# A change to a kernel

A Trainium2 kernel in Tile for eight cores. Each change is traced through the code before it is run; then its result is given, and at the end why.

## The inputs

From the reference program:

~~~python
D_MODEL = 1024
BATCH = 1
SEQ = 1024
DEPTH = 2
N_A = DEPTH // 2
N_B = DEPTH - N_A
HEAD_DIM = 64
N_MAIN_HEADS = 12
D_MAIN = N_MAIN_HEADS * HEAD_DIM
N_MEM_HEADS = 4
D_MEMH = N_MEM_HEADS * HEAD_DIM
D_MIX = D_MAIN + D_MEMH
MEM_LEN = 256
D_DECAY_LORA = 64
D_AAA_LORA = 64
D_GATE_LORA = 160
D_SHIFT = 3 * D_MAIN + D_DECAY_LORA + D_AAA_LORA + D_GATE_LORA
D_IN_A = D_SHIFT + D_MEMH
D_IN_B = 2 * D_MAIN + D_MEMH
D_KV = 2 * D_MAIN + N_MAIN_HEADS
D_FF = 256 * (-(-8 * D_MODEL // (3 * 256)))
BLOCK_Q = 128
RMS_EPS = 1e-6
GN_EPS = 64e-5
ATTN_SCALE = HEAD_DIM ** -0.5
NEG_INF = -1e30
kernel_name = "rwkv7_fox_yoco_memory_hybrid"
_drawn_inputs = setup_float32
def setup_float32(seed: int = 0) -> dict:
    key = jax.random.key(0)
    ks = iter(jax.random.split(key, 40))
    f32 = jnp.float32
    def nrm(shape, scale):
        return jax.random.normal(next(ks), shape, f32) * scale
    def gain(shape):
        return 1.0 + nrm(shape, 0.02)
    d = D_MODEL
    return {
        "x": nrm((BATCH, SEQ, d), 1.0),
        "mem": nrm((BATCH, MEM_LEN, d), 1.0),
        "mix_norm": gain((DEPTH, d)),
        "w_out": nrm((DEPTH, D_MIX, d), 0.5 * D_MIX ** -0.5),
        "mem_norm": gain((DEPTH, d)),
        "w_mem_kv": nrm((DEPTH, d, 2 * D_MEMH), d ** -0.5),
        "mem_q_gain": gain((DEPTH, HEAD_DIM)),
        "mem_k_gain": gain((DEPTH, HEAD_DIM)),
        "ffn_norm": gain((DEPTH, d)),
        "w_gate_up": nrm((DEPTH, d, 2 * D_FF), d ** -0.5),
        "w_down": nrm((DEPTH, D_FF, d), 0.5 * D_FF ** -0.5),
        "a_w_in": nrm((N_A, d, D_IN_A), d ** -0.5),
        "a_mu": jax.random.uniform(next(ks), (N_A, D_SHIFT), f32),
        "a_w0": nrm((N_A, D_MAIN), 0.5),
        "a_w_up": nrm((N_A, D_DECAY_LORA, D_MAIN), 0.1),
        "a_a0": nrm((N_A, D_MAIN), 0.5),
        "a_a_up": nrm((N_A, D_AAA_LORA, D_MAIN), 0.5 * D_AAA_LORA ** -0.5),
        "a_g_up": nrm((N_A, D_GATE_LORA, D_MAIN), D_GATE_LORA ** -0.5),
        "a_k_k": 0.85 + nrm((N_A, D_MAIN), 0.05),
        "a_k_a": 1.0 + nrm((N_A, D_MAIN), 0.05),
        "a_r_k": nrm((N_A, N_MAIN_HEADS, HEAD_DIM), 0.1),
        "a_lnx_g": gain((N_A, D_MAIN)),
        "a_lnx_b": nrm((N_A, D_MAIN), 0.02),
        "kv_norm": gain((d,)),
        "w_kv": nrm((d, D_KV), d ** -0.5),
        "b_f": 2.0 + nrm((N_MAIN_HEADS,), 0.5),
        "k_gain": gain((HEAD_DIM,)),
        "b_w_in": nrm((N_B, d, D_IN_B), d ** -0.5),
        "b_q_gain": gain((N_B, HEAD_DIM)),
    }
def setup_float32(seed=0):
    import zlib
    import numpy as np
    out = dict(_drawn_inputs(seed))
    spreads = {}
    factors = {'mix_norm': 5.516,
     'mem_norm': 27.988,
     'mem_q_gain': 27.265,
     'mem_k_gain': 28.731,
     'ffn_norm': 20.93,
     'a_k_k': 64.0,
     'a_k_a': 3.89,
     'a_lnx_g': 64.0,
     'a_lnx_b': 64.0,
     'kv_norm': 50.464,
     'k_gain': 155.452,
     'b_q_gain': 51.049,
     'a_w0': 2.811,
     'a_w_up': 3.545,
     'b_f': 9.479}
    for name, (base, spread) in spreads.items():
        noise = np.random.default_rng([zlib.crc32(name.encode()), seed]).standard_normal(out[name].shape)
        drawn = base * np.exp(spread * noise) if base else spread * noise
        out[name] = __import__('jax').numpy.asarray(drawn.astype(out[name].dtype))
    for name, factor in factors.items():
        out[name] = (out[name] * factor).astype(out[name].dtype)
    return out
def setup_inputs():
    return {k: jnp.asarray(v).astype(jnp.bfloat16) for k, v in setup_float32(0).items()}
~~~

## The kernel

This version passes the check below. Parts that the changes do not touch are left out, as marked.

~~~python
import numpy as np
import ml_dtypes
import concourse.bass as bass
from concourse import mybir
from concourse.kernels.custom_comms.mesh import tile_mesh_einops_device
# ... lines 6 to 11 stand in the diff
AX = mybir.AxisListType
RG = [list(range(8))]
CDEC = float(np.exp(-0.5))
# ... lines 15 to 18 left out
def _consts():
    p = np.arange(128)
    s, t = p[:, None], p[None, :]
    blk64 = (s // 64) == (t // 64)
    blk32 = (s // 32) == (t // 32)
    blk16 = (s // 16) == (t // 16)
    m = {}
# ... lines 26 to 44 stand in the diff
    V, A, T, G = nc.vector, nc.scalar, nc.tensor, nc.gpsimd
    C = _consts()
    ins = {k: v[tuple(slice(None) for _ in v.shape)] for k, v in ins.items()}
    pid = nc.sync.partition_id()
    off = (pid // 2) * 192 + (pid % 2) * 64
    headA = (pid // 2) * 3 + (pid % 2)
    out = outs[0]
    def mm(o, l, r, start=True, stop=True):
        return T.matmul(o, l, r, start=start, stop=stop)
    def r32(t):
        return t.bitcast(F32)
    flip = [0]
    def evac(o, i):
        flip[0] ^= 1
        if flip[0]:
            V.tensor_copy(o, i)
        else:
            A.copy(o, i)
    with tc.sbuf_pool(name="per", bufs=1) as per:
        ld = nc.sync.dma_start
        xo = per.tile([128, 1024], BF, name="xo")
        ld(out=xo[:], in_=ins["x"][0, bass.ds(pid * 128, 128), :])
        def const(name, dt, pool=None):
            a = C[name]
            t = (pool or per).tile(list(a.shape), dt, name="c_" + name)
            src = nc.inline_tensor(a, name="k_" + name)
            ld(out=t[:], in_=src[:])
# ... lines 72 to 115 stand in the diff
                o_ = 192 * (c // 2) + 64 * (c % 2)
                lo = 64 * (c % 2)
                ld(out=wout[lo:128, c, :], in_=ins["w_out"][l, o_ + lo:o_ + 128, :])
            ld(out=wout[:, 8:10, :], in_=ins["w_out"][l, 768:1024, :].rearrange("(k p) c -> p k c", p=128))
        def load_ffn(l, wgu, wdn):
            src = ins["w_gate_up"][l].rearrange("(k p) c -> p k c", p=128)
# ... lines 122 to 125 left out
        cb = per.tile([128, 3], F32, name="cb")
        for i, val in enumerate((1e-6, 8 * float(np.log(2.0)), 64e-5 * VS * VS)):
            V.memset(cb[:, i:i + 1], val)
        def rsq(o, i, scale, eps=0):
# ... lines 130 to 156 stand in the diff
            tile_mesh_einops_device(tc, dst, src, rearrange=pat, replica_groups=RG)
        def hrhs(k, half, kt_n=4):
# ... lines 159 to 237 stand in the diff
                for j in range(2):
                    mm(p[:], memT[:, j, :], wout[:, 8 + j, cs], j == 0, False)
                for c in (0, 2, 4, 6, 1, 3, 5, 7):
# ... lines 241 to 247 stand in the diff
                for ct in range(3):
                    w = widths[ct]
                    pg = ps.tile([128, 512], F32, tag="p", name="pg")
                    pu = ps.tile([128, 512], F32, tag="p", name="pu")
                    for k in range(8):
                        mm(v3(pg[:w]), wgu[:, k, 128 * ct:128 * ct + w], hrhs(k, half), k == 0, k == 7)
                    for k in range(8):
                        mm(v3(pu[:w]), wgu[:, k, 352 + 128 * ct:352 + 128 * ct + w], hrhs(k, half), k == 0, k == 7)
                    th = sb.tile([128, 512], F32, tag="th", name="th")
                    A.activation(th[:w], pg[:w], ACT.Tanh, scale=0.5)
                    sg = sb.tile([128, 512], F32, tag="sg", name="sg")
                    V.scalar_tensor_tensor(sg[:w], th[:w], 1.0, pg[:w], OP.add, OP.mult)
                    V.scalar_tensor_tensor(act[:w, ct, 4 * half:4 * half + 4, :], v3(sg[:w]), 0.5 * FS, v3(pu[:w]), OP.mult, OP.mult)
            for nh in range(2):
                cs = slice(512 * nh, 512 * nh + 512)
                for tt in range(8):
                    p = ps.tile([128, 512], F32, tag="p", name="pd")
                    for ct in range(3):
                        w = widths[ct]
                        mm(p[:], act[:w, ct, tt, :], wdn[:w, ct, cs], ct == 0, ct == 2)
                    evac(part[:, tt, cs], p[:])
            for nh in range(2):
                cs = slice(512 * nh, 512 * nh + 512)
                alltoall(recv[:, :, cs], part[:, :, cs])
            for nh in range(2):
                cs = slice(512 * nh, 512 * nh + 512)
                p = ps.tile([128, 512], F32, tag="p", name="pr")
# ... lines 275 to 347 stand in the diff
                    t1 = sb.tile([128, 128], F32, tag="t1", name="t1")
                    A.activation(t1[:w], p[:w, 1:129], ACT.Copy, scale=om[:w])
                    us = sb.tile([128, 128], F32, tag="us", name="us")
                    V.scalar_tensor_tensor(us[:w], p[:w, 0:128], mu[:w], t1[:w], OP.mult, OP.add)
                    if ct == 0:
                        A.activation(lor[0:64, 0, :], us[0:64], ACT.Tanh)
                        V.tensor_copy(lor[64:128, 0, :], us[64:128])
                    else:
                        th = sb.tile([128, 128], F32, tag="t1", name="thl")
# ... lines 357 to 372 stand in the diff
            Btok = la.tile([128, 8, 128], F16, name="Btok")
            Ktok = la.tile([128, 8, 128], F16, name="Ktok")
            Vtok = la.tile([128, 8, 128], F16, name="Vtok")
# ... lines 376 to 380 left out
            V.tensor_scalar(om3[:], P("mu_r", 0, 3), -1.0, 1.0, OP.mult, OP.add)
            mu_v16 = lap.tile([128, 2], F32, name="mu_v16")
            V.tensor_scalar(mu_v16[:, 0:1], P("mu_v"), VS, None, OP.mult)
            V.tensor_scalar(mu_v16[:, 1:2], om3[:, 2:3], VS, None, OP.mult)
            hw0 = lap.tile([128, 2], F32, name="hw0")
            V.tensor_scalar(hw0[:, 0:1], P("a_w0"), 0.5, None, OP.mult)
            V.tensor_scalar(hw0[:, 1:2], P("a_a0"), 0.5, None, OP.mult)
            kah = lap.tile([128, 2], F32, name="kah")
            V.tensor_scalar(kah[:, 0:1], P("a_k_a"), 0.5, None, OP.mult)
# ... lines 390 to 396 stand in the diff
                        for k in range(8):
                            mm(v3(p[:, 512 * half:512 * half + 512]), wrkv[:, k, i, :], hrhs(k, half), k == 0, k == 7)
# ... lines 399 to 410 left out
                    p = ps.tile([128, 1024], F32, tag="pp", name="plo")
# ... lines 412 to 431 left out
                pn = ps.tile([128, 1024], F32, tag="pp", name="pn")
# ... lines 433 to 440 left out
                V.scalar_tensor_tensor(kk[:], ks[:], P("a_k_k"), kinv[:], OP.mult, OP.mult)
                mk = sb.tile([128, 1024], F16, name="mk")
# ... lines 443 to 471 left out
                pb = ps.tile([128, 1024], F32, tag="pp", name="pb")
# ... lines 473 to 480 left out
                for src, kind in ((k16, 0), (bp, 1), (kp, 2), (vs, 3)):
                    pt = ps.tile([128, 1024], F32, tag="pp", name="ptk")
                    for q in range(8):
                        mm(pt[:, 128 * q:128 * q + 128], src[:, 128 * q:128 * q + 128], ident[:])
                    if kind == 0:
                        for h in range(2):
                            o_ = X[:, 8 * h:8 * h + 8, 0:64]
                            i_ = pt[:].rearrange("p (q h d) -> p q h d", q=8, h=2)[:, :, h, :]
                            evac(o_, i_)
# ... lines 490 to 495 stand in the diff
            wout = wA.tile([128, 10, 1024], BF, name="wout")
            wgu = wA.tile([128, 8, 704], BF, name="wgu")
            wdn = wA.tile([128, 3, 1024], BF, name="wdn")
            load_wout(0, wout)
            load_ffn(0, wgu, wdn)
            U4 = gath[:].rearrange("p r k t -> p (r k t)").rearrange("p (u f t) -> p u f t", u=16, f=4)
# ... lines 502 to 506 left out
            S = la.tile([128, 16, 64], F16, name="S")
# ... lines 508 to 510 left out
            with tc.psum_pool(name="ps2", bufs=6) as ps, tc.psum_pool(name="psy", bufs=1) as psyp:
                s2C = tc.sbuf_pool(name="s2", bufs=1, side="right")
                sb = s2C.__enter__()
                NL = sb.tile([128, 16, 128], F16, name="NL")
# ... lines 515 to 523 left out
                for pg in range(2):
                    for h in range(2):
                        hs = slice(64 * h, 64 * h + 64)
                        q = ps.tile([128, 4, 128], F32, tag="p", name="pL")
                        for i in range(4):
# ... lines 529 to 545 stand in the diff
                        q = ps.tile([128, 4, 128], F32, tag="p", name="pI")
                        if acc is not None:
                            mm(q[:], ident[:], acc[b][:], True, False)
# ... lines 549 to 650 left out
                yr = sb.tile([128, 1024], F32, name="yr")
                for half in range(2):
                    hs = slice(512 * half, 512 * half + 512)
                    q = ps.tile([128, 512], F32, tag="p", name="pMu")
                    mm(q[:], on64[:], ys[:, hs])
                    V.tensor_tensor(yc[:, hs], r32(ys[:, hs]), q[:], OP.subtract)
# ... lines 657 to 668 stand in the diff
            part = lb.tile([128, 8, 1024], F16, name="part")
            recv = lb.tile([128, 8, 1024], F16, name="recv")
# ... lines 671 to 678 stand in the diff
                wb_s = ins["b_w_in"][0].rearrange("(k p) c -> p k c", p=128)
                ld(out=wst[:, :, 0:128], in_=wkv_s[:, :, bass.ds(off, 128)])
                ld(out=wst[:, :, 128:256], in_=wkv_s[:, :, bass.ds(off + 768, 128)])
                ld(out=wst[:, :, 256:258], in_=wkv_s[:, :, bass.ds(headA + 1536, 2)])
                ld(out=wst[:, :, 258:386], in_=wb_s[:, :, bass.ds(off + 768, 128)])
                ld(out=wst[:, :, 386:514], in_=wb_s[:, :, bass.ds(off, 128)])
                ld(out=wst[:, :, 514:770], in_=wb_s[:, :, 1536:1792])
                ld(out=bfv[:], in_=ins["b_f"].unsqueeze(1)[bass.ds(headA, 2), :])
# ... lines 687 to 698 stand in the diff
            gs = lb.tile([128, 8, 128], F16, name="gs")
            causal = const("causal", BF)
            idb = lb.tile([128, 128], BF, name="idb")
            V.tensor_copy(idb[:], ident[:])
            CS = 64.0
            for h in range(2):
                oh = 64 - 64 * h
# ... lines 706 to 712 stand in the diff
                        mm(v3(pf[:, 512 * half:512 * half + 512]), wB[:, k, 256:258], hrhs(k, half), k == 0, k == 7)
                ft = lambda nm, dt=F32: sb.tile([2, 1024], dt, name=nm)
# ... lines 715 to 738 left out
                    p = ps.tile([128, 1024], F32, tag="pp", name="pkq")
# ... lines 740 to 744 left out
                    pn = ps.tile([128, 1024], F32, tag="pp", name="pnb")
# ... lines 746 to 753 left out
                for tp in range(4):
                    p = ps.tile([128, 2, 512], F32, tag="pp", name="pvg")
                    for i in range(2):
# ... lines 757 to 759 left out
                        for k in range(8):
                            mm(p[:, i, 128:256], gath[:, tt, k, :], wB[:, k, 258:386], k == 0, k == 7)
                    V.tensor_copy(Vt[:, 2 * tp:2 * tp + 2, :], p[:, :, 0:128])
# ... lines 763 to 768 stand in the diff
                    om = sb.tile([128, 128], F16, tag="om", name="om")
                    for h in range(2):
                        s = ps.tile([128, 1024], F32, tag="s", name="sc")
# ... lines 772 to 777 left out
                        mx = sb.tile([128, 1], F32, tag="mx", name="mx")
                        V.tensor_reduce(mx[:], s[:, :nk], AX.X, OP.max)
                        nm = sb.tile([128, 1], F32, tag="nm", name="nm")
                        V.tensor_scalar(nm[:], mx[:], -0.125, None, OP.mult)
                        pr = sb.tile([128, 1024], F16, tag="pr", name="pr")
                        sm = sb.tile([128, 1], F32, tag="sm", name="sm")
                        A.activation(pr[:, :nk], s[:, :nk], ACT.Exp, bias=nm[:], scale=0.125, accum_out=sm[:])
                        ri = sb.tile([128, 1], F32, tag="ri", name="ri")
                        V.reciprocal(ri[:], sm[:])
                        pT = sb.tile([128, 8, 128], F16, tag="pT", name="pT")
                        for k0 in range(0, qb + 1, 4):
                            k1 = min(qb + 1, k0 + 4)
                            q = ps.tile([128, 4, 128], F32, tag="pt", name="ptq")
# ... lines 791 to 793 left out
                        po = ps.tile([128, 64], F32, tag="po", name="po")
                        for kb in range(qb + 1):
                            mm(po[:], pT[:, kb, :], Vt[:, kb, 64 * h:64 * h + 64], kb == 0, kb == qb)
                        hs = slice(64 * h, 64 * h + 64)
                        V.scalar_tensor_tensor(om[:, hs], po[:], ri[:], gs[:, qb, hs], OP.mult, OP.mult)
                    q = ps.tile([128, 128], F32, tag="po", name="pmt")
                    mm(q[:], om[:], ident[:])
# ... lines 801 to 812 stand in the diff
~~~

## The check

Each version is built for the chip and then run in the instruction-level simulator with its race detector on. The run must end, and the outputs must be finite and agree with the reference within bounds. A version can fail by a data race, a semaphore race, a deadlock, NaN or inf, wrong values, a read of memory that it has not written, or a refusal by the build. The simulator fills memory that was never written with NaN and refuses most reads of bytes that still belong to an earlier tile. Tile gives a tile its slot at its first write; tiles of one tag take their slots in the order in which the code first writes them, while other ready work may be reordered; a deadlock over slots is found when the kernel is built. The race detector takes semaphore waits and drains, with what follows from them, as order. Queue order serves between TensorE's matmuls and transposes, except in the row-tile case below; on another engine it does not order a compute instruction's write after an earlier compute instruction's read, whatever the distance. It also counts as data races, when nothing orders them, two engines on one PSUM bank and 32-partition quadrant, reads included; two matmuls from different row tiles of one tiling mode into one bank and quadrant; and two Pool instructions in which different Q7 cores both read or both write the same 16 partitions, the cores being counted from each operand's start partition. A wait on an engine's compute instruction covers its earlier compute instructions. Most reads of SBUF or PSUM bytes last written under another tensor's name are refused, padding included.

## Change 1, to the kernel above

~~~diff
--- before.py
+++ after.py
@@ -6,6 +6,7 @@
 F32 = mybir.dt.float32
 F32R = mybir.dt.float32r
 F16 = mybir.dt.float16
+I32 = mybir.dt.int32
 BF = mybir.dt.bfloat16
 ACT = mybir.ActivationFunctionType
 OP = mybir.AluOpType
@@ -26,19 +27,12 @@
     m["ident"] = (s == t).astype(np.float16)
     su = (blk64 & (s < t)).astype(np.float32)
     iu = (blk64 & (s <= t)).astype(np.float32)
-    m["mask4"] = np.stack([-su, iu, -su, iu], 1).astype(np.float32)
+    m["mask4"] = np.stack([-su, iu, -su, iu], 1).astype(np.float16)
     sl = (blk64 & (s > t)).astype(np.float32)
-    m["masklow"] = np.repeat((-sl)[:, None, :], 4, 1).astype(np.float32)
-    rep = lambda a: np.repeat(a[:, None, :], 4, 1).astype(np.float16)
-    m["m16"] = rep(blk16)
-    m["m32"] = rep(blk32 & ~blk16)
-    m["m64"] = rep(blk64 & ~blk32)
+    m["mm4"] = np.stack([-sl, blk16, blk32 & ~blk16, blk64 & ~blk32], 1).astype(np.float16)
     m["ones"] = blk64.astype(np.float32)
     m["id64"] = (np.arange(64)[None, :] == (p % 64)[:, None]).astype(np.float32)
     m["causal"] = np.where(t <= s, 0.0, -1e30).astype(ml_dtypes.bfloat16)
-    sc = np.ones((128, 1024), np.float32)
-    sc[:, ::64] = 0.0
-    m["scan"] = sc
     return m
 def kernel(tc, ins, outs):
     nc = tc.nc
@@ -72,44 +66,59 @@
             return t
         ident = const("ident", F16)
         prow = per.tile([128, 128], BF, name="prow")
+        prowA = per.tile([11, 128], BF, name="prowA")
+        V.memset(prowA[:], 0.0)
         V.memset(prow[:], 0.0)
         R = {}
+        RA = {}
         row = [0]
+        ld(out=prowA[0:8, :], in_=ins["mix_norm"][0:1].rearrange("l (k p) -> (l k) p", p=128))
+        xp = per.tile([1, 1024], BF, name="xp")
+        ld(out=xp[:], in_=ins["x"][0, bass.ds((pid * 128 + 1023) % 1024, 1), :])
+        ld(out=prowA[8:10, :], in_=ins["a_mu"][:, 2304:2560].rearrange("o (k p) -> (o k) p", p=128))
+        ld(out=prowA[10:11, 0:32], in_=ins["a_mu"][:, 2560:2592])
+        RA.update(mix0=0, mu_l=8, mu_l2=10)
+        flag = per.tile([1, 1], F32, name="flag")
+        fsrc = nc.inline_tensor(np.array([[0.0]] + [[1.0]] * 7, np.float32), name="k_flag")
+        ld(out=flag[:], in_=fsrc[bass.ds(pid, 1), :])
         def prm(name, ap, n):
             ld(out=prow[row[0]:row[0] + n, :ap.shape[-1]], in_=ap)
             R[name] = row[0]
             row[0] += n
-        for nm in ("mix_norm", "mem_norm", "ffn_norm"):
-            prm(nm, ins[nm].rearrange("l (k p) -> (l k) p", p=128), 16)
-        prm("kv_norm", ins["kv_norm"].rearrange("(k p) -> k p", p=128), 8)
-        prm("mu_l", ins["a_mu"][:, 2304:2560].rearrange("o (k p) -> (o k) p", p=128), 2)
-        prm("mu_l2", ins["a_mu"][:, 2560:2592], 1)
-        for i, nm in enumerate(("mu_r", "mu_k", "mu_v")):
-            prm(nm, ins["a_mu"][:, bass.ds(off + 768 * i, 128)], 1)
-        for nm in ("a_w0", "a_a0", "a_k_k", "a_k_a", "a_lnx_g", "a_lnx_b"):
-            prm(nm, ins[nm][:, bass.ds(off, 128)], 1)
-        prm("a_r_k", ins["a_r_k"].rearrange("o h d -> o (h d)")[:, bass.ds(off, 128)], 1)
-        for nm, src in (("mq0", ins["mem_q_gain"][0:1, :]), ("mq1", ins["mem_q_gain"][1:2, :]),
-                        ("mk0", ins["mem_k_gain"][0:1, :]), ("mk1", ins["mem_k_gain"][1:2, :]),
-                        ("kg", ins["k_gain"].unsqueeze(0)), ("qg", ins["b_q_gain"][0:1, :])):
-            ld(out=prow[row[0]:row[0] + 1, 0:64], in_=src)
-            ld(out=prow[row[0]:row[0] + 1, 64:128], in_=src)
-            R[nm] = row[0]
-            row[0] += 1
-        flag = per.tile([1, 1], F32, name="flag")
-        fsrc = nc.inline_tensor(np.array([[0.0]] + [[1.0]] * 7, np.float32), name="k_flag")
-        ld(out=flag[:], in_=fsrc[bass.ds(pid, 1), :])
+        def prm2(name, ap, n):
+            ld(out=prow[row[0]:row[0] + n, :].rearrange("r (a c) -> r a c", a=2),
+               in_=ap.unsqueeze(1).to_broadcast([n, 2, 64]))
+            R[name] = row[0]
+            row[0] += n
+        def load_params():
+            prm("mem_l", ins["mem_norm"].rearrange("l (k p) -> (l k) p", p=128)[bass.ds((pid // 4) * 8, 8), :], 8)
+            prm2("mkl", ins["mem_k_gain"][bass.ds(pid // 4, 1), :], 1)
+            prm2("mq", ins["mem_q_gain"], 2)
+            prm("mu_r", ins["a_mu"][:, 0:2304].rearrange("o (i c) -> (o i) c", i=3)[:, bass.ds(off, 128)], 3)
+            R["mu_k"], R["mu_v"] = R["mu_r"] + 1, R["mu_r"] + 2
+            for nm in ("a_w0", "a_a0", "a_k_k", "a_k_a", "a_lnx_g", "a_lnx_b"):
+                prm(nm, ins[nm][:, bass.ds(off, 128)], 1)
+            prm("a_r_k", ins["a_r_k"].rearrange("o h d -> o (h d)")[:, bass.ds(off, 128)], 1)
+            prm("mix_norm", ins["mix_norm"].rearrange("l (k p) -> (l k) p", p=128), 16)
+            prm("ffn_norm", ins["ffn_norm"].rearrange("l (k p) -> (l k) p", p=128), 16)
+            prm("kv_norm", ins["kv_norm"].rearrange("(k p) -> k p", p=128), 8)
+            prm2("kg", ins["k_gain"].unsqueeze(0), 1)
+            prm2("qg", ins["b_q_gain"][0:1, :], 1)
         w_in = ins["a_w_in"][0].rearrange("(k p) c -> p k c", p=128)
         gath = per.tile([128, 8, 8, 128], F16, name="gath")
         hTo = per.tile([128, 8, 128], F16, name="hTo")
         xm = per.tile([128, 1024], F32, name="xm")
+        ssm = per.tile([128, 2], F32, name="ssm")
         memT = per.tile([128, 2, 128], F16, name="memT")
         mixr = per.tile([128, 8, 128], F16, name="mixr")
         mainT = per.tile([128, 8, 128], F16, name="mainT")
-        kmT = [per.tile([128, 2, 256], F32R, name=f"kmT{l}") for l in range(2)]
-        vm = [per.tile([128, 2, 256], F16, name=f"vm{l}") for l in range(2)]
+        kall = per.tile([128, 8, 256], F32R, name="kall")
+        vall = per.tile([128, 8, 2, 64], F16, name="vall")
         prm32 = per.tile([128, 128], F32, name="prm32")
+        prmA = per.tile([128, 11], F32, name="prmA")
         def P(name, k=0, n=1):
+            if name in RA:
+                return prmA[:, RA[name] + k:RA[name] + k + n]
             return prm32[:, R[name] + k:R[name] + k + n]
         def load_wout(l, wout):
             for c in range(8):
@@ -130,27 +139,37 @@
             n = o.shape[0]
             A.activation(o, i, ACT.Ln, scale=scale, bias=cb[:n, eps:eps + 1])
             A.activation(o, o, ACT.Exp, scale=-0.5)
-        def rstd_of(sb, src, junk, np_=128):
-            ss = sb.tile([128, 1], F32, tag="ss", name="ss")
-            A.activation(junk, src, ACT.Square, accum_out=ss[:np_])
-            rs = sb.tile([128, 1], F32, tag="rs", name="rs")
-            rsq(rs[:np_], ss[:np_], 1.0 / 1024)
-            return rs
-        def norm_T(sb, ps, src, dst, gain):
+        def newton(sb, x, w, n=128):
+            y = sb.tile([128, w], F32, tag="nwy", name="nwy")[:n]
+            t = sb.tile([128, w], F32, tag="nwt", name="nwt")[:n]
+            V.tensor_scalar(t.bitcast(I32), x.bitcast(I32), 1, -1, OP.logical_shift_right, OP.bitwise_xor)
+            V.tensor_scalar(y.bitcast(I32), t.bitcast(I32), 0x5f3759df + 1, None, OP.add)
+            for c_ in (3.0, 12.0):
+                if w == 1:
+                    V.scalar_tensor_tensor(t, y, x, y, OP.mult, OP.mult)
+                else:
+                    V.tensor_tensor(t, y, y, OP.mult)
+                    V.tensor_tensor(t, t, x, OP.mult)
+                V.scalar_tensor_tensor(y, t, c_, y, OP.subtract, OP.mult)
+            return y
+        def sumsq(sb, src, ss, n=128):
             junk = sb.tile([128, 1024], F16, tag="junk", name="junk")
-            rs = rstd_of(sb, src, junk[:])
+            A.activation(junk[:n, :src.shape[-1]], src, ACT.Square, accum_out=ss)
+        def norm_T(sb, ps, src, ss, dst, gain):
+            x_ = sb.tile([128, 1], F32, tag="nwx", name="nwx")
+            V.tensor_scalar(x_[:], ss[:, 0:1], ss[:, 1:2], 1024e-6, OP.add, OP.add)
+            y = newton(sb, x_[:], 1)
             xn = sb.tile([128, 1024], F16, tag="xn", name="xn")
-            V.tensor_scalar(xn[:], src, rs[:], None, OP.mult)
             for hf in range(2):
+                V.tensor_scalar(xn[:, 512 * hf:512 * hf + 512], src[:, 512 * hf:512 * hf + 512], y, 2.0, OP.mult, OP.mult)
                 p = ps.tile([128, 4, 128], F32, tag="p", name="pT")
                 for k in range(4):
                     mm(p[:, k, :], xn[:, 128 * (4 * hf + k):128 * (4 * hf + k + 1)], ident[:])
                 d = dst[:, 4 * hf:4 * hf + 4, :]
                 if gain is None:
-                    evac(d, p[:])
+                    (A.copy if hf else V.tensor_copy)(d, p[:])
                 else:
                     V.tensor_tensor(d, p[:], gain[:, 4 * hf:4 * hf + 4].unsqueeze(2).to_broadcast([128, 4, 128]), OP.mult)
-            return rs, xn
         def gather(dst, src, pat):
             tile_mesh_einops_device(tc, dst, src, repeat=pat, replica_groups=RG)
         def alltoall(dst, src, pat="R p S c -> S p R c"):
@@ -159,79 +178,78 @@
             return gath[:, 4 * half:4 * half + 4, k, :]
         def v3(ap):
             return ap.rearrange("p (a b) -> p a b", b=128)
-        def head_rs(sb, src4, n):
-            sq = sb.tile([128, n, 64], F32, tag="hsq", name="hsq")
-            A.activation(sq[:], src4, ACT.Square)
-            ss = sb.tile([128, n], F32, tag="hss", name="hss")
-            V.tensor_reduce(ss[:], sq[:], AX.X, OP.add)
-            rs = sb.tile([128, n], F32, tag="hrs", name="hrs")
-            rsq(rs[:], ss[:], 1.0 / 64)
-            return rs
-        def mem_kv(sb, ps, wm, memn, l):
+        def head_scale(sb, ps, src, gain, dst):
+            sq = sb.tile([128, 256], F32R, tag="hsq", name="hsq")
+            A.activation(sq[:], src, ACT.Square)
+            pn = ps.tile([128, 256], F32, tag="m", name="pmn")
+            mm(pn[:], c_ones[:], sq[:])
+            rs = sb.tile([128, 256], F32, tag="hrs", name="hrs")
+            rsq(rs[:], pn[:], 1.0 / 64)
+            V.scalar_tensor_tensor(dst, src, gain, rs[:], OP.mult, OP.mult)
+        def mem_kv(sb, ps, memx, wmk, wmv):
+            ss = sb.tile([128, 2], F32, tag="mss", name="mss")
             for mt in range(2):
-                hm = sb.tile([128, 8, 128], F16, tag="hm", name="hm")
+                sumsq(sb, memx[:, mt, :], ss[:, mt:mt + 1])
+            V.tensor_scalar(ss[:], ss[:], 1024e-6, None, OP.add)
+            y = newton(sb, ss[:], 2)
+            hm = sb.tile([128, 8, 256], F16, tag="hm", name="hm")
+            memn = sb.tile([128, 2, 1024], F16, tag="memn", name="memn")
+            for mt in range(2):
+                V.tensor_scalar(memn[:, mt, :], memx[:, mt, :], y[:, mt:mt + 1], 2.0, OP.mult, OP.mult)
                 for hf in range(2):
-                    p = ps.tile([128, 4, 128], F32, tag="p", name="pm")
+                    p = ps.tile([128, 4, 128], F32, tag="m", name="pm")
                     for k in range(4):
                         mm(p[:, k, :], memn[:, mt, 128 * (4 * hf + k):128 * (4 * hf + k + 1)], ident[:])
-                    g_ = P("mem_norm", 8 * l + 4 * hf, 4).unsqueeze(2).to_broadcast([128, 4, 128])
-                    V.tensor_tensor(hm[:, 4 * hf:4 * hf + 4, :], p[:], g_, OP.mult)
-                p = ps.tile([128, 512], F32, tag="p", name="pkv")
+                    g_ = P("mem_l", 4 * hf, 4).unsqueeze(2).to_broadcast([128, 4, 128])
+                    V.tensor_tensor(hm[:, 4 * hf:4 * hf + 4, 128 * mt:128 * mt + 128], p[:], g_, OP.mult)
+            p = ps.tile([128, 256], F32, tag="m", name="pmk")
+            for k in range(8):
+                mm(p[:], wmk[:, k, :], hm[:, k, :], k == 0, k == 7)
+            kn = sb.tile([128, 256], F32R, tag="kn", name="kn")
+            head_scale(sb, ps, p[:], P("mkl"), kn[:])
+            pv = ps.tile([128, 2, 64], F32, tag="m", name="pmv")
+            for mt in range(2):
                 for k in range(8):
-                    mm(p[:], hm[:, k, :], wm[:, k, :], k == 0, k == 7)
-                evac(vm[l][:, mt, :], p[:, 256:512])
-                kraw = sb.tile([128, 4, 64], F32, tag="kraw", name="kraw")
-                A.copy(kraw[:], p[:, 0:256].rearrange("p (h d) -> p h d", d=64))
-                rs = head_rs(sb, kraw[:], 4)
-                kn = sb.tile([128, 4, 64], F32, tag="kn", name="kn")
-                V.tensor_tensor(kn[:], kraw[:], rs[:].unsqueeze(2).to_broadcast([128, 4, 64]), OP.mult)
-                knf = kn[:].rearrange("p h d -> p (h d)")
-                for j in range(2):
-                    pt = ps.tile([128, 128], F32, tag="p", name="pkt")
-                    mm(pt[:], knf[:, 128 * j:128 * j + 128], id32[:])
-                    V.tensor_scalar(kmT[l][:, j, 128 * mt:128 * mt + 128], pt[:], P(f"mk{l}"), None, OP.mult)
+                    mm(pv[:, mt, :], hm[:, k, 128 * mt:128 * mt + 128], wmv[:, k, :], k == 0, k == 7)
+            vn = sb.tile([128, 2, 64], F16, tag="vn", name="vn")
+            A.copy(vn[:], pv[:])
+            gather(kall[:], kn[:], "R p c -> S p R c")
+            gather(vall[:].rearrange("p r a b -> p r (a b)"), vn[:].rearrange("p a b -> p (a b)"), "R p c -> S p R c")
         def mem_attn(sb, ps, hT, wq, l):
-            p = ps.tile([128, 256], F32, tag="p", name="pq")
-            for k in range(8):
-                mm(p[:], hT[:, k, :], wq[:, k, :], k == 0, k == 7)
-            qr = sb.tile([128, 4, 64], F32, tag="kraw", name="qr")
-            A.copy(qr[:], p[:].rearrange("p (h d) -> p h d", d=64))
-            rs = head_rs(sb, qr[:], 4)
-            qn = sb.tile([128, 4, 64], F32, tag="kn", name="qn")
-            V.tensor_tensor(qn[:], qr[:], rs[:].unsqueeze(2).to_broadcast([128, 4, 64]), OP.mult)
-            qf = qn[:].rearrange("p h d -> p (h d)")
+            p = ps.tile([128, 256], F32, tag="m", name="pq")
             for j in range(2):
-                qT = [sb.tile([128, 128], F32R, tag=f"qT{h}", name=f"qT{h}") for h in range(2)]
-                pt = ps.tile([128, 128], F32, tag="p", name="pqt")
-                mm(pt[:], qf[:, 128 * j:128 * j + 128], id32[:])
+                for k in range(8):
+                    mm(p[:, 128 * j:128 * j + 128], wq[:, k, 128 * j:128 * j + 128], hT[:, k, :], k == 0, k == 7)
+            qT = sb.tile([128, 2, 128], F32R, tag="qT", name="qT")
+            head_scale(sb, ps, p[:], P("mq", l), qT[:].rearrange("p j t -> p (j t)"))
+            mx = sb.tile([128, 4], F32, tag="mmx", name="mmx")
+            sm = sb.tile([128, 4], F32, tag="msm", name="msm")
+            pr = sb.tile([128, 4, 256], F16, tag="mpr", name="mpr")
+            for j in range(2):
+                s = ps.tile([128, 2, 256], F32, tag="m", name="ms")
                 for h in range(2):
-                    V.memset(r32(qT[h][:]), 0.0)
                     hs = slice(64 * h, 64 * h + 64)
-                    V.tensor_scalar(qT[h][hs, :], pt[hs, :], P(f"mq{l}")[hs, :], None, OP.mult)
-                po = ps.tile([128, 128], F32, tag="p", name="po")
+                    mm(s[:, h, :], qT[hs, j, :], kall[hs, 4 * l + 2 * j + h, :])
+                V.tensor_reduce(mx[:, 2 * j:2 * j + 2], s[:], AX.X, OP.max)
+                V.tensor_scalar(mx[:, 2 * j:2 * j + 2], mx[:, 2 * j:2 * j + 2], -0.125, None, OP.mult)
                 for h in range(2):
-                    s = ps.tile([128, 256], F32, tag="p", name="s")
-                    mm(s[:], qT[h][:], kmT[l][:, j, :])
-                    mx = sb.tile([128, 1], F32, tag="mx", name="mx")
-                    V.tensor_reduce(mx[:], s[:], AX.X, OP.max)
-                    nm = sb.tile([128, 1], F32, tag="nm", name="nm")
-                    V.tensor_scalar(nm[:], mx[:], -0.125, None, OP.mult)
-                    pr = sb.tile([128, 256], F16, tag="pr", name="pr")
-                    sm = sb.tile([128, 1], F32, tag="sm", name="sm")
-                    A.activation(pr[:], s[:], ACT.Exp, bias=nm[:], scale=0.125, accum_out=sm[:])
-                    ri = sb.tile([128, 1], F32, tag="ri", name="ri")
-                    V.reciprocal(ri[:], sm[:])
-                    V.tensor_scalar(pr[:], pr[:], ri[:], None, OP.mult)
-                    ptp = ps.tile([128, 2, 128], F32, tag="p", name="ptp")
+                    i = 2 * j + h
+                    A.activation(pr[:, i, :], s[:, h, :], ACT.Exp, bias=mx[:, i:i + 1], scale=0.125, accum_out=sm[:, i:i + 1])
+            V.reciprocal(sm[:], sm[:])
+            V.tensor_tensor(pr[:], pr[:], sm[:].unsqueeze(2).to_broadcast([128, 4, 256]), OP.mult)
+            pT = sb.tile([128, 4, 2, 128], F16, tag="mpT", name="mpT")
+            for j in range(2):
+                ptp = ps.tile([128, 4, 128], F32, tag="m", name="mptp")
+                for i in range(4):
+                    mm(ptp[:, i, :], pr[:, 2 * j + i // 2, 128 * (i % 2):128 * (i % 2) + 128], ident[:])
+                A.copy(pT[:, 2 * j:2 * j + 2, :, :].rearrange("p a b t -> p (a b) t"), ptp[:])
+            for j in range(2):
+                po = ps.tile([128, 128], F32, tag="m", name="mpo")
+                for h in range(2):
                     for m in range(2):
-                        mm(ptp[:, m, :], pr[:, 128 * m:128 * m + 128], ident[:])
-                    pT = sb.tile([128, 2, 128], F16, tag="pT", name="pT")
-                    evac(pT[:], ptp[:])
-                    c0 = 128 * j + 64 * h
-                    for m in range(2):
-                        mm(po[64 * h:64 * h + 64, :], vm[l][:, m, c0:c0 + 64], pT[:, m, :], m == 0, m == 1)
-                evac(memT[:, j, :], po[:])
-        def w_out_stage(ps, wout, resid, dst):
+                        mm(po[64 * h:64 * h + 64, :], vall[:, 4 * l + 2 * j + h, m, :], pT[:, 2 * j + h, m, :], m == 0, m == 1)
+                A.copy(memT[:, j, :], po[:])
+        def w_out_stage(sb, ps, wout, resid, dst, ss):
             for nh in range(2):
                 p = ps.tile([128, 512], F32, tag="p", name="pw")
                 cs = slice(512 * nh, 512 * nh + 512)
@@ -241,7 +259,8 @@
                     lo = 64 * (c % 2)
                     mm(p[:], mixr[lo:128, c, :], wout[lo:128, c, cs], False, c == 7)
                 V.tensor_tensor(dst[:, cs], p[:], resid[:, cs], OP.add)
-        def ffn(sb, ps, wgu, wdn, part, recv, resid, dst):
+                sumsq(sb, dst[:, cs], ss[:, nh:nh + 1])
+        def ffn(sb, ps, wgu, wdn, part, recv, resid, dst, after):
             widths = [128, 128, 96]
             act = sb.tile([128, 3, 8, 128], F16, tag="act", bufs=1, name="act")
             for half in range(2):
@@ -275,73 +294,79 @@
                 for r in range(8):
                     mm(p[:], id16x[:], recv[:, r, cs], r == 0, r == 7)
                 V.tensor_tensor(dst[:, cs], p[:], resid[:, cs], OP.add)
-        id32 = per.tile([128, 128], F32, name="id32")
+                after(nh)
         id16x = per.tile([128, 128], F16, name="id16x")
-        V.tensor_copy(id32[:], ident[:])
         V.tensor_scalar(id16x[:], ident[:], 1.0 / FS, None, OP.mult)
         laC = tc.sbuf_pool(name="la", bufs=1, side="right")
         la = laC.__enter__()
         if True:
             lapC = tc.sbuf_pool(name="lap", bufs=1)
             lap = lapC.__enter__()
-            xp = lap.tile([1, 1024], BF, name="xp")
-            ld(out=xp[:], in_=ins["x"][0, bass.ds((pid * 128 + 1023) % 1024, 1), :])
             wl = lap.tile([128, 8, 288], BF, name="wl")
             ld(out=wl[:], in_=w_in[:, :, 2304:2592])
+            load_params()
+            memx = lap.tile([128, 2, 1024], BF, name="memx")
+            ld(out=memx[:], in_=ins["mem"][0].rearrange("(k p) d -> p k d", p=128))
             wrkv = lap.tile([128, 8, 3, 128], BF, name="wrkv")
-            for i in (1, 0, 2):
-                ld(out=wrkv[:, :, i, :], in_=w_in[:, :, bass.ds(off + 768 * i, 128)])
+            ld(out=wrkv[:, :, 1, :], in_=w_in[:, :, bass.ds(off + 768, 128)])
+            wmk = lap.tile([128, 8, 128], BF, name="wmk")
+            wmv = lap.tile([128, 8, 64], BF, name="wmv")
+            wms = ins["w_mem_kv"].rearrange("l (k p) c -> p (l k) c", p=128)[:, bass.ds((pid // 4) * 8, 8), :]
+            ld(out=wmk[:, :, 0:64], in_=wms[:, :, bass.ds((pid % 4) * 64, 64)])
+            ld(out=wmk[:, :, 64:128], in_=wms[:, :, bass.ds((pid % 4) * 64, 64)])
+            ld(out=wmv[:], in_=wms[:, :, bass.ds((pid % 4) * 64 + 256, 64)])
             lup = lap.tile([128, 128], BF, name="lup")
             ld(out=lup[0:64, :], in_=ins["a_w_up"][0, :, bass.ds(off, 128)])
             ld(out=lup[64:128, :], in_=ins["a_a_up"][0, :, bass.ds(off, 128)])
             gup = lap.tile([128, 2, 128], BF, name="gup")
             ld(out=gup[:, 0, :], in_=ins["a_g_up"][0, 0:128, bass.ds(off, 128)])
             ld(out=gup[0:32, 1, :], in_=ins["a_g_up"][0, 128:160, bass.ds(off, 128)])
+            for i in (0, 2):
+                ld(out=wrkv[:, :, i, :], in_=w_in[:, :, bass.ds(off + 768 * i, 128)])
             c_ones = per.tile([128, 128], F32R, name="onesr")
             ones32 = const("ones", F32)
             V.tensor_copy(c_ones[:], ones32[:])
-            scanm = const("scan", F32, lap)
-            mask4 = const("mask4", F32, la)
-            masklow = const("masklow", F32, la)
-            m16, m32, m64 = const("m16", F16, la), const("m32", F16, la), const("m64", F16, la)
+            scanm = lap.tile([128, 1024], F32, name="scanm")
+            G.memset(scanm[:], 1.0)
+            G.memset(scanm[:].rearrange("p (c t) -> p c t", t=64)[:, :, 0:1], 0.0)
+            wq0 = lap.tile([128, 8, 256], BF, name="wq0")
+            ld(out=wq0[:], in_=w_in[:, :, 2592:2848])
+            mask4 = const("mask4", F16, la)
+            mm4 = const("mm4", F16, la)
+            b4 = lambda i: mm4[:, i, :].unsqueeze(1).to_broadcast([128, 4, 128])
             id64 = const("id64", F32, lap)
-            mpC = tc.sbuf_pool(name="mp", bufs=1)
-            mp = mpC.__enter__()
-            memx = mp.tile([128, 2, 1024], BF, name="memx")
-            ld(out=memx[:], in_=ins["mem"][0].rearrange("(k p) d -> p k d", p=128))
-            wm = []
-            for l in range(2):
-                w = mp.tile([128, 8, 512], BF, name=f"wm{l}")
-                ld(out=w[:], in_=ins["w_mem_kv"][l].rearrange("(k p) c -> p k c", p=128))
-                wm.append(w)
-            wq0 = mp.tile([128, 8, 256], BF, name="wq0")
-            ld(out=wq0[:], in_=w_in[:, :, 2592:2848])
+            psmC = tc.psum_pool(name="psm", bufs=2)
+            psm = psmC.__enter__()
             LG = lap.tile([128, 8, 3, 128], F16, name="LG")
-            with tc.psum_pool(name="ps0", bufs=8) as ps, tc.sbuf_pool(name="s0", bufs=2) as sb:
-                pp = ps.tile([128, 128], F32, tag="p", name="pprm")
-                prb = sb.tile([128, 128], F16, tag="prb", name="prb")
-                mm(pp[:], prow[:], ident[:])
-                A.copy(prm32[:], pp[:])
-                norm_T(sb, ps, xo[:], hTo[:], P("mix_norm", 0, 8))
+            with tc.psum_pool(name="ps0", bufs=6) as ps, tc.sbuf_pool(name="s0", bufs=2) as sb:
+                pp = ps.tile([128, 11], F32, tag="p", name="pprmA")
+                mm(pp[:], prowA[:], ident[0:11, 0:11])
+                V.tensor_copy(prmA[:], pp[:])
+                sso = sb.tile([128, 2], F32, name="sso")
+                for hf in range(2):
+                    sumsq(sb, xo[:, 512 * hf:512 * hf + 512], sso[:, hf:hf + 1])
+                norm_T(sb, ps, xo[:], sso, hTo[:], P("mix0", 0, 8))
                 gather(gath[:].rearrange("p r k t -> p r (k t)"), hTo[:].rearrange("p k t -> p (k t)"), "R p c -> S p R c")
-                jk = sb.tile([128, 1024], F16, tag="junk", name="jk")
-                rsp = rstd_of(sb, xp[:], jk[0:1, :], 1)
+                ssp = sb.tile([128, 1], F32, name="ssp")
+                sumsq(sb, xp[:], ssp[0:1, :], 1)
+                V.tensor_scalar(ssp[0:1, :], ssp[0:1, :], 1024e-6, None, OP.add)
+                yp = newton(sb, ssp[0:1, :], 1, 1)
                 rsf = sb.tile([1, 1], F16, tag="rsf", name="rsf")
-                V.tensor_tensor(rsf[:], rsp[0:1, :], flag[:], OP.mult)
+                V.scalar_tensor_tensor(rsf[:], yp, 2.0, flag[:], OP.mult, OP.mult)
                 pv = ps.tile([128, 8], F32, tag="p", name="pv")
                 for k in range(8):
                     mm(pv[:, k:k + 1], xp[0:1, 128 * k:128 * k + 128], rsf[:])
                 hpv = sb.tile([128, 8], F16, tag="hpv", name="hpv")
-                V.tensor_tensor(hpv[:], pv[:], P("mix_norm", 0, 8), OP.mult)
+                V.tensor_tensor(hpv[:], pv[:], P("mix0", 0, 8), OP.mult)
                 lor = sb.tile([128, 3, 128], F16, tag="lor", name="lor")
                 V.memset(lor[:, 2, :], 0.0)
                 for ct in range(3):
                     w = 128 if ct < 2 else 32
                     p = ps.tile([128, 129], F32, tag="p", name="pl")
                     for k in range(8):
+                        mm(p[:w, 1:129], wl[:, k, 128 * ct:128 * ct + w], hTo[:, k, :], k == 0, k == 7)
+                    for k in range(8):
                         mm(p[:w, 0:1], wl[:, k, 128 * ct:128 * ct + w], hpv[:, k:k + 1], k == 0, k == 7)
-                    for k in range(8):
-                        mm(p[:w, 1:129], wl[:, k, 128 * ct:128 * ct + w], hTo[:, k, :], k == 0, k == 7)
                     mu = P("mu_l", ct) if ct < 2 else P("mu_l2")
                     om = sb.tile([128, 1], F32, tag="om", name="om")
                     V.tensor_scalar(om[:], mu, -1.0, 1.0, OP.mult, OP.add)
@@ -357,16 +382,11 @@
                         A.activation(th[:w], us[:w], ACT.Tanh, scale=0.5)
                         V.tensor_scalar(lor[:w, ct, :], th[:w], 0.5, 0.5, OP.mult, OP.add)
                 gather(LG[:].rearrange("p r k t -> p r (k t)"), lor[:].rearrange("p k t -> p (k t)"), "R p c -> S p R c")
-            with tc.psum_pool(name="psm", bufs=4) as ps, tc.sbuf_pool(name="sm", bufs=2) as sb:
-                memn = mp.tile([128, 2, 1024], F16, name="memn")
-                for mt in range(2):
-                    jk = sb.tile([128, 1024], F16, tag="junk", name="jk")
-                    rs = rstd_of(sb, memx[:, mt, :], jk[:])
-                    V.tensor_scalar(memn[:, mt, :], memx[:, mt, :], rs[:], None, OP.mult)
-                for l in range(2):
-                    mem_kv(sb, ps, wm[l], memn, l)
-                mem_attn(sb, ps, hTo, wq0, 0)
-            mpC.__exit__(None, None, None)
+                pp = ps.tile([128, 128], F32, tag="p", name="pprm")
+                mm(pp[:], prow[:], ident[:])
+                A.copy(prm32[:], pp[:])
+            smC = tc.sbuf_pool(name="sm", bufs=1)
+            sm_ = smC.__enter__()
             KR = la.tile([128, 8, 2, 128], F32R, name="KR")
             BK = la.tile([128, 2, 1024], F32R, name="BK")
             X = la.tile([128, 16, 128], F16, name="X")
@@ -390,7 +410,8 @@
             V.tensor_scalar(kah[:, 1:2], P("a_k_a"), -0.5, 1.0, OP.mult, OP.add)
             rkb = lap.tile([128, 128], F32R, name="rkb")
             V.tensor_scalar(rkb[:], ones32[:], P("a_r_k"), None, OP.mult)
-            with tc.psum_pool(name="ps1", bufs=4) as ps, tc.sbuf_pool(name="s1", bufs=1) as sb:
+            with tc.psum_pool(name="ps1", bufs=3) as ps, tc.sbuf_pool(name="s1", bufs=1) as sb:
+                mem_kv(sm_, psm, memx, wmk, wmv)
                 def proj(i):
                     p = ps.tile([128, 1024], F32, tag="pp", name="pj")
                     for half in range(2):
@@ -490,6 +511,9 @@
                     else:
                         d = (None, Btok, Ktok, Vtok)[kind]
                         evac(d[:], v3(pt[:]))
+                mem_attn(sm_, psm, hTo, wq0, 0)
+            smC.__exit__(None, None, None)
+            psmC.__exit__(None, None, None)
             lapC.__exit__(None, None, None)
             wAC = tc.sbuf_pool(name="wA", bufs=1)
             wA = wAC.__enter__()
@@ -529,17 +553,17 @@
                             p = 4 * pg + i
                             mm(q[:, i, :], KR[hs, p, 0, :], BK[hs, 0, 128 * p:128 * p + 128])
                         u0 = 8 * h + 4 * pg
-                        V.tensor_tensor(NL[:, u0:u0 + 4, :], q[:], masklow[:], OP.mult)
+                        V.tensor_tensor(NL[:, u0:u0 + 4, :], q[:], b4(0), OP.mult)
                 NB = 4
                 bt = lambda nm: [sb.tile([128, 4, 128], F16, name=f"{nm}{b}") for b in range(NB)]
                 D, DL, E32, E64 = bt("D"), bt("DL"), bt("E32"), bt("E64")
                 X1, Z = bt("X1"), bt("Z")
                 for b in range(NB):
                     us = slice(4 * b, 4 * b + 4)
-                    V.tensor_tensor(D[b][:], U4[:, us, 0, :], m16[:], OP.mult)
-                    V.tensor_tensor(DL[b][:], NL[:, us, :], m16[:], OP.mult)
-                    G.tensor_tensor(E32[b][:], NL[:, us, :], m32[:], OP.mult)
-                    G.tensor_tensor(E64[b][:], NL[:, us, :], m64[:], OP.mult)
+                    V.tensor_tensor(D[b][:], U4[:, us, 0, :], b4(1), OP.mult)
+                    V.tensor_tensor(DL[b][:], NL[:, us, :], b4(1), OP.mult)
+                    G.tensor_tensor(E32[b][:], NL[:, us, :], b4(2), OP.mult)
+                    G.tensor_tensor(E64[b][:], NL[:, us, :], b4(3), OP.mult)
                     V.tensor_tensor(X1[b][:], D[b][:], ident[:].unsqueeze(1).to_broadcast([128, 4, 128]), OP.add)
                 def prod(L_, R_, dst, acc=None):
                     for b in range(NB):
@@ -657,12 +681,15 @@
                     A.activation(y2[:, hs], yc[:, hs], ACT.Square)
                     q2 = ps.tile([128, 512], F32, tag="p", name="pVar")
                     mm(q2[:], on64[:], y2[:, hs])
-                    rsq(yr[:, hs], q2[:], 1.0, 2)
+                    A.activation(yr[:, hs], q2[:], ACT.Ln, bias=cb[:, 2:3])
+                for half in range(2):
+                    hs = slice(512 * half, 512 * half + 512)
+                    A.activation(yr[:, hs], yr[:, hs], ACT.Exp, scale=-0.5)
                     V.scalar_tensor_tensor(yc[:, hs], yc[:, hs], P("a_lnx_g"), yr[:, hs], OP.mult, OP.mult)
                     V.tensor_tensor(yc[:, hs], yc[:, hs], bv[:, hs], OP.add)
                     V.tensor_tensor(mainT[:, 4 * half:4 * half + 4, :], v3(yc[:, hs]), v3(gate[:, hs]), OP.mult)
                 alltoall(mixr[:], mainT[:])
-                w_out_stage(ps, wout, xo, xm)
+                w_out_stage(sb, ps, wout, xo, xm, ssm)
                 s2C.__exit__(None, None, None)
             laC.__exit__(None, None, None)
         with tc.sbuf_pool(name="lb", bufs=1) as lb:
@@ -671,8 +698,12 @@
             x1 = lb.tile([128, 1024], F32, name="x1")
             bfv = lb.tile([2, 1], BF, name="bfv")
             wB = lb.tile([128, 8, 770], F16, name="wB")
-            with tc.psum_pool(name="ps3", bufs=8) as ps, tc.sbuf_pool(name="s3", bufs=2) as sb:
-                norm_T(sb, ps, xm[:], hTo[:], P("ffn_norm", 0, 8))
+            smC = tc.sbuf_pool(name="smb", bufs=1)
+            sm_ = smC.__enter__()
+            psmC = tc.psum_pool(name="psmb", bufs=2)
+            psm = psmC.__enter__()
+            with tc.psum_pool(name="ps3", bufs=6) as ps, tc.sbuf_pool(name="s3", bufs=2) as sb:
+                norm_T(sb, ps, xm[:], ssm, hTo[:], P("ffn_norm", 0, 8))
                 gather(gath[:].rearrange("p r k t -> p r (k t)"), hTo[:].rearrange("p k t -> p (k t)"), "R p c -> S p R c")
                 wst = sb.tile([128, 8, 770], BF, tag="wst", bufs=1, name="wst")
                 wkv_s = ins["w_kv"].rearrange("(k p) c -> p k c", p=128)
@@ -687,12 +718,12 @@
                 for k in range(8):
                     G.tensor_scalar(wB[:, k, 0:258], wst[:, k, 0:258], P("kv_norm", k), None, OP.mult)
                     G.tensor_scalar(wB[:, k, 258:770], wst[:, k, 258:770], P("mix_norm", 8 + k), None, OP.mult)
-                ffn(sb, ps, wgu, wdn, part, recv, xm, x1)
+                ffn(sb, ps, wgu, wdn, part, recv, xm, x1,
+                    lambda nh: sumsq(sb, x1[:, 512 * nh:512 * nh + 512], ssm[:, nh:nh + 1]))
                 load_wout(1, wout)
                 load_ffn(1, wgu, wdn)
-                norm_T(sb, ps, x1[:], hTo[:], None)
+                norm_T(sb, ps, x1[:], ssm, hTo[:], None)
                 gather(gath[:].rearrange("p r k t -> p r (k t)"), hTo[:].rearrange("p k t -> p (k t)"), "R p c -> S p R c")
-                mem_attn(sb, ps, hTo, wB[:, :, 514:770], 1)
             kau = [lb.tile([128, 1024], F16, name=f"kau{h}") for h in range(2)]
             qau = [lb.tile([128, 1024], F16, name=f"qau{h}") for h in range(2)]
             Vt = lb.tile([128, 8, 128], F16, name="Vt")
@@ -706,7 +737,8 @@
                 G.memset(kau[h][oh:oh + 64, :], 0.0)
                 G.memset(qau[h][oh:oh + 64, :], 0.0)
                 G.memset(qau[h][oh:oh + 3, :], 8.0 * CS)
-            with tc.psum_pool(name="ps4", bufs=4) as ps, tc.sbuf_pool(name="s4", bufs=1) as sb:
+            with tc.psum_pool(name="ps4", bufs=3) as ps, tc.sbuf_pool(name="s4", bufs=1) as sb:
+                mem_attn(sm_, psm, hTo, wB[:, :, 514:770], 1)
                 pf = ps.tile([2, 1024], F32, tag="pp", name="pf")
                 for half in range(2):
                     for k in range(8):
@@ -763,6 +795,7 @@
                     tg = sb.tile([128, 2, 128], F32, tag="tg", bufs=2, name="tg")
                     A.activation(tg[:], p[:, :, 128:256], ACT.Tanh, scale=0.5)
                     V.tensor_scalar(gs[:, 2 * tp:2 * tp + 2, :], tg[:], 0.5, 0.5, OP.mult, OP.add)
+            psmC.__exit__(None, None, None)
             with tc.psum_pool(name="ps5", bufs=2) as ps, tc.sbuf_pool(name="s5", bufs=3) as sb:
                 for qb in range(7, -1, -1):
                     nk = 128 * (qb + 1)
@@ -801,12 +834,16 @@
                     evac(mainT[:, qb, :], q[:])
                 alltoall(mixr[:], mainT[:])
             with tc.psum_pool(name="ps6", bufs=8) as ps, tc.sbuf_pool(name="s6", bufs=2) as sb:
-                w_out_stage(ps, wout, x1, xm)
-                norm_T(sb, ps, xm[:], hTo[:], P("ffn_norm", 8, 8))
+                w_out_stage(sb, ps, wout, x1, xm, ssm)
+                norm_T(sb, ps, xm[:], ssm, hTo[:], P("ffn_norm", 8, 8))
                 gather(gath[:].rearrange("p r k t -> p r (k t)"), hTo[:].rearrange("p k t -> p (k t)"), "R p c -> S p R c")
                 yo = sb.tile([128, 1024], BF, tag="yo", name="yo")
-                ffn(sb, ps, wgu, wdn, part, recv, xm, yo)
-                fin = sb.tile([128, 8, 1024], BF, tag="fin", bufs=1, name="fin")
-                gather(fin[:], yo[:], "R p c -> S p R c")
-                ld(out=out[0].rearrange("(r p) c -> p r c", p=128), in_=fin[:])
+                fin = [sb.tile([128, 8, 512], BF, tag="fin", name=f"fin{i}") for i in range(2)]
+                oT = out[0].rearrange("(r p) c -> p r c", p=128)
+                def finish(nh):
+                    cs = slice(512 * nh, 512 * nh + 512)
+                    gather(fin[nh][:], yo[:, cs], "R p c -> S p R c")
+                    ld(out=oT[:, :, cs], in_=fin[nh][:])
+                ffn(sb, ps, wgu, wdn, part, recv, xm, yo, finish)
+            smC.__exit__(None, None, None)
         wAC.__exit__(None, None, None)
~~~

### Trace

1. Hunks in order.
- Constants: `I32` is added, `mask4` goes to F16, `masklow`/`m16`/`m32`/`m64` merge into `mm4`, and `scan` goes.
- Parameters: `prowA` [11,128] with `RA`, `prm2`, `load_params`; `ssm`, `kall`, `vall`, `prmA`.
- `newton`, `sumsq` and a new `norm_T` replace `rstd_of`.
- `head_scale` and rewritten `mem_kv`/`mem_attn` use PSUM tag `m`. Each core makes one memory head, then gathers.
- `w_out_stage` and `ffn` gain `sumsq` and `after`.
- Layer A: loads reordered, `scanm` memset on Pool, pools `psm` (2) and `ps0` (6), late `prm32`, pool `sm`; `ps1` drops to 3.
- Masks go through `b4`. The GN loop is split into Ln, then Exp.
- Layer B: `smb`, `psmb`, `ps3` 6, `ps4` 3, `mem_attn` moved; the output goes out in two halves through `fin`.

2. Is the Newton scale right? `t = ~(x>>1)`, then adding `0x5f3759df + 1` gives magic − (x>>1). The add runs in fp32, since the Trainium skill's VectorE page says integers are exact only below 2^24. Rounding near 1.6e9 costs about 64 mantissa units, so the seed stays good. Trip one: t = x·y², y ← (t−3)y = −2y1. Trip two: t = 4x·y1², y ← (t−12)(−2y1) = 16·y2. The callers multiply by 2, giving 32/sqrt(sum + 1024e-6), which is rsqrt(mean + 1e-6). This agrees with the old value.

3. Are parameter rows written before use? `prowA`: rows 0–7, 8–9 and 10, with columns 32–127 of row 10 zeroed by the memset. `prow`: 8+1+2+3+6+1 = 21, +16 = 37, +16 = 53, +8 = 61, +2 = 63 rows, under 128. `off` is at most 3·192+64 = 640, and 640+128 = 768 fits `c` of the `(o i) c` view. Before `prm32` is filled, only `mix0`, `mu_l` and `mu_l2` are read, all in `RA`. `mu_k` and `mu_v` are rows `mu_r`+1 and +2. Closed by `A.copy(prm32[:], pp[:])`, which precedes the first other `P`.

4. PSUM budget. Start: 2 + 6 = 8 banks. `ps1`: 3 tiles of 4 KiB are 6 banks, +2 = 8. `ps3`: 6 + 2. `ps4`: 6 + 2. `psmC.__exit__` comes before `ps5`. With two `m` slots, `pq` takes one and `pmn` the other. `pmn` frees after `rsq`, `pq` after the multiply, and the two `ms` tiles then follow. `pmk`/`pmn` behave alike, followed by `pmv`. No slot cycle appears. SBUF totals cannot be formed, as many tiles lie in left-out lines.

5. Memory K/V distribution. Core pid serves layer pid//4 and head pid%4, so `kall` index R = 4l + head; `mem_attn` reads `4 * l + 2 * j + h`. `wmk` holds the same 64 columns twice, so each half of `kn` is a full copy of the head's keys, and either partition half of `kall` is usable. For `vall`, slot R holds [mem rows, 2, 64], read with m = 0, 1. All values are written by the gathers. One question stays: `kn` and `kall` are F32R, and the Trainium skill's DMA page states that a float32r destination always casts, which is for GpSimd-issued DMA only. The queue used inside `tile_mesh_einops_device` is not printed, so this stays unresolved.

6. Scores in `mem_attn`. The lines:
`s = ps.tile([128, 2, 256], F32, tag="m", name="ms")`
`hs = slice(64 * h, 64 * h + 64)`
`mm(s[:, h, :], qT[hs, j, :], kall[hs, 4 * l + 2 * j + h, :])`
Per partition `s` is 2·256·4 = 2048 bytes, exactly one bank.
Trip j=0, h=0: both operands are at partitions 0–63, K=64, row tile 0; the output is all 128 partitions, bytes 0–1023.
Trip j=0, h=1: operands at partitions 64–127, K=64, row tile 64; the output is all 128 partitions, bytes 1024–2047 of the same bank.
j=1 repeats this in the other slot. Both matmuls have one shape, so one tiling mode, with different row tiles, the same bank and all four quadrants.

7. Does anything order the two? They are neighbours on TensorE. `V.tensor_reduce(mx[:, 2 * j:2 * j + 2], s[:], AX.X, OP.max)` waits for both but sits after both. No engine's result lies between them, and `qT` and `kall` are complete before h=0. The Trainium skill's PSUM page says two TensorE writes from different row tiles of one mode into one bank and quadrant collide, and that software must synchronise them. Tile gives two TensorE instructions only queue order on a bank, and the check does not accept that across row tiles. Disjoint columns do not help, since the collision is by bank.

8. Could the passing kernel share this pattern? The removed code padded: `V.memset(r32(qT[h][:]), 0.0)` and `mm(s[:], qT[h][:], kmT[l][:, j, :])` used all 128 rows, one row tile. `pL`, with the same F32R operands and `hs`, allocates `q` inside the `h` loop, one bank per row tile. `w_out_stage` mixes K=128 with K=64 at partition 64 only, which are two modes and one 64-row tile. None of these writes one bank from row tiles 0 and 64. The suspicion stands.

9. Other matmuls in the hunk. `po[64 * h:64 * h + 64, :]` uses K=128 and column tiles 0 and 64, so different quadrants; fine. `mptp` and `pq` have K=128. `c_ones` with `sq` has K=128. `prowA` has K=11 at row 0, alone in its bank. Swapping the two `pl` groups is harmless: each group is complete before the next `first_mm`, and clearing touches bits, not data.

10. Vector and Pool. `head_scale` takes one PSUM tensor (`src`), a pointer scalar and SBUF `rs`. Pool operands `NL`, `mm4`, `E32` and `scanm` are all SBUF. Both `scanm` memsets cover 128 partitions from 0, so each Q7 core keeps to its own 16 partitions. The strided zero write overlaps the first and is tracked by Tile.

11. Remaining places. `ssm` columns 0 and 1 are written by `sumsq` for nh = 0, 1 before each `norm_T` that reads `ssm`. The F16 `junk` squares cover the sources that `rstd_of` squared before. GN: the Ln uses `cb[:, 2:3]`, and Exp follows in its own loop over the same `hs`. `fin` has two tiles in two `bufs`, each fully gathered before its store. `smb` closes after `ps6`, within `lb`.

12. Weighing. The F32R gather is an open build question resting on an unseen helper. The row-tile conflict in `ms` is on printed lines and arises on every schedule in both layers, for j = 0 and 1. The forecast is a PSUM data race between the h=0 and h=1 score matmuls, first met in the layer-A `mem_attn`.

Verdict before the run: it fails with a data race (chance of passing: 10 in 100).

### Result

The version failed with a data race.

~~~text
concourse.bass_interp.WorkerRaceCondition: Worker process crashed during simulation: 1 (exit code 1), 2 (exit code 1), 3 (exit code 1), 4 (exit code 1), 5 (exit code 1), 6 (exit code 1), 7 (exit code 1), 8 (exit code 1)
Worker 1 raised bass_rust.PsumBankConflict: PSUM bank conflict (core 0): PE WRITE(ms_679) and the earlier PE WRITE(ms_679) both use PSUM bank 1, partitions 0-31, and nothing orders them: the earlier instruction is PE instruction #397 and engine PE is only synchronized with PE instructions through #355. PSUM collision: two Tensor Engine matmuls from different row tiles (stationary operands at SBUF partitions 0 and 64, tiling mode 64x128) write the same PSUM bank quadrant (partitions 0-127 and 0-127) without ordering. The PE array runs different row tiles of one tiling mode concurrently; on trn2 [cut]
Prior Instruction I-680 :  PE Matmult out=[dt.float32@ms_679_set:[[512, 128], [1, 256]]] in=[dt.float32r@kall_121_set+512:[[2048, 64], [1, 256]], dt.float32r@qT_660_set+128:[[256, 64], [1, 128]]] start_tensor_calc=True stop_tensor_calc=True tile_size=(64, 128) tile_position=(0, 0)  layer=timed_kernel
Current Instruction I-681 :  PE Matmult out=[dt.float32@ms_679_set+256:[[512, 128], [1, 256]]] in=[dt.float32r@kall_121_set+131840:[[2048, 64], [1, 256]], dt.float32r@qT_660_set+16512:[[256, 64], [1, 128]]] start_tensor_calc=True stop_tensor_calc=True tile_size=(64, 128) tile_position=(64, 0)  layer=timed_kernel
Prior Instruction Traceback:
File "kernel.py", line 514, in kernel
mem_attn(sm_, psm, hTo, wq0, 0)
File "kernel.py", line 232, in mem_attn
mm(s[:, h, :], qT[hs, j, :], kall[hs, 4 * l + 2 * j + h, :])
File "kernel.py", line 47, in mm
return T.matmul(o, l, r, start=start, stop=stop)
~~~

## Trying a fix

Steps 6 and 7 found it: I-680 and I-681 are the `h` = 0 and `h` = 1 score matmuls, both into `ms_679` in bank 1, at tile positions (0, 0) and (64, 0). Each needs its own bank, so `s` moves inside the `h` loop, as `pL` has it.

~~~diff
--- before.py
+++ after.py
@@ -227,13 +227,12 @@
             pr = sb.tile([128, 4, 256], F16, tag="mpr", name="mpr")
             for j in range(2):
-                s = ps.tile([128, 2, 256], F32, tag="m", name="ms")
-                for h in range(2):
-                    hs = slice(64 * h, 64 * h + 64)
-                    mm(s[:, h, :], qT[hs, j, :], kall[hs, 4 * l + 2 * j + h, :])
-                V.tensor_reduce(mx[:, 2 * j:2 * j + 2], s[:], AX.X, OP.max)
-                V.tensor_scalar(mx[:, 2 * j:2 * j + 2], mx[:, 2 * j:2 * j + 2], -0.125, None, OP.mult)
                 for h in range(2):
                     i = 2 * j + h
-                    A.activation(pr[:, i, :], s[:, h, :], ACT.Exp, bias=mx[:, i:i + 1], scale=0.125, accum_out=sm[:, i:i + 1])
+                    hs = slice(64 * h, 64 * h + 64)
+                    s = ps.tile([128, 256], F32, tag="m", name="ms")
+                    mm(s[:], qT[hs, j, :], kall[hs, 4 * l + i, :])
+                    V.tensor_reduce(mx[:, i:i + 1], s[:], AX.X, OP.max)
+                    V.tensor_scalar(mx[:, i:i + 1], mx[:, i:i + 1], -0.125, None, OP.mult)
+                    A.activation(pr[:, i, :], s[:], ACT.Exp, bias=mx[:, i:i + 1], scale=0.125, accum_out=sm[:, i:i + 1])
             V.reciprocal(sm[:], sm[:])
             V.tensor_tensor(pr[:], pr[:], sm[:].unsqueeze(2).to_broadcast([128, 4, 256]), OP.mult)
~~~

Two live `ms` tiles never share a bank, and a slot's next matmul waits for the Exp that read the earlier one. Tag `m` keeps its two slots, so the pools still total 8 banks; each `s` frees after its own Exp, so no slot cycle forms. Both calls of `mem_attn` are mended. What remains is a fault that the early stop hid, in layer B or in the values from `newton`; a pass is likelier than not. Chance of passing: 73 in 100.

The patched version passed the check.

The run confirms that one `ms` tile per head removes the conflict, and the values hold in both layers; it was not run on a chip. The patch cures the fault. It gives up the joint `V.tensor_reduce` and `V.tensor_scalar` over two heads, now four of each per call in place of two. The two slots of `m` now hold two heads' scores in place of four, so the `j` = 1 scores wait for earlier Exps.

## Why change 1 failed

The deciding rule is on the Trainium skill's PSUM page: two matmuls from different row tiles of one tiling mode may not write one bank and quadrant at the same time, and software must order them. Before the change the zeroed halves of `qT{h}` let each score matmul contract over all 128 partitions, so only one row tile was used.

On a chip the failing version would be exposed too: that page measured error 1004 at four or more fp32 columns per matmul, and these write 256.

The trace in hindsight. The forecast before the first run was right. Steps 6 and 7 decided it, and step 8 correctly found the old protection in the zero padding.

Step 12 claims more than the run shows when it says that the conflict arises on every schedule, in both layers, for j = 0 and 1. The offsets in the message (`kall` +512, `qT` +128) name the j=1 pair, although the j=0 tile is written first. The j=0 pair was not the one reported, so other work, with a wait that orders the pair, may have come between its matmuls; the run shows the fault for j=1 in layer A only.

Step 5 left the F32R gather open as a build question. The build went through and the patched version, which keeps that gather, passed, so the doubt is settled. Step 4 formed no SBUF total because of left-out lines; the build settles that too.

To carry over. When a change puts matmuls of one tiling mode on different row tiles, as when K=64 slices at partitions 0 and 64 replace zero-padded K=128 operands, check that they do not write the same PSUM bank and quadrant without a wait that orders them: disjoint columns and TensorE queue order do not separate them.
